# A change to a kernel

A Trainium2 kernel in raw Bass. Each change is traced through the code before it is run; then its result is given, and at the end why.

## The inputs

From the reference program:

~~~python
D_MODEL = 1024
BATCH = 1
SEQ = 256
DEPTH = 2
DEC_BATCH = 8
DEC_SEQ = 1
PAST_LEN = 2048
PAGE_SIZE = 128
MIX_DIM = 2 * D_MODEL
RWKV_DIM = MIX_DIM // 2
RWKV_HEAD = 64
RWKV_HEADS = RWKV_DIM // RWKV_HEAD
DECAY_LORA = 64
AAA_LORA = 64
GATE_LORA = 160
RWKV_PROJ = 3 * RWKV_DIM + DECAY_LORA + AAA_LORA + GATE_LORA
RWKV_GN_EPS = 64e-5
SC_DIM = MIX_DIM // 4
SC_WIDTH = 3
SC_PROJ = 3 * SC_DIM
SSM_DIM = MIX_DIM // 4
SSM_HEADDIM = 64
SSM_HEADS = SSM_DIM // SSM_HEADDIM
SSM_GROUPS = 2
SSM_STATE = 128
SSM_CONV = 4
SSM_CONV_DIM = SSM_DIM + 2 * SSM_GROUPS * SSM_STATE
SSM_PROJ = SSM_DIM + SSM_CONV_DIM + SSM_HEADS
SSD_CHUNK = 128
IN_COLS = RWKV_PROJ + SC_PROJ + SSM_PROJ
D_FF = 2816
NORM_EPS = 1e-6
kernel_name = 'hymba_rwkv7_shortconv_mamba2_macaron_step'
~~~

The reference program's inputs, by name, type and shape:

~~~text
x_prompt: float32 [1, 256, 1024]
x_sample: float32 [8, 1, 1024]
state_rwkv_shift: float32 [2, 8, 3360]
state_rwkv_wkv: float32 [2, 8, 16, 64, 64]
state_sc_buf: float32 [2, 8, 2, 512]
state_ssm_conv: float32 [2, 8, 3, 1024]
state_ssm: float32 [2, 8, 8, 64, 128]
norm_ffn1: float32 [2, 1024]
ffn1_w_in: float32 [2, 1024, 5632]
ffn1_w_out: float32 [2, 2816, 1024]
norm_mix: float32 [2, 1024]
w_in: float32 [2, 1024, 6440]
rwkv_mu: float32 [2, 3360]
rwkv_w0: float32 [2, 1024]
rwkv_w2: float32 [2, 64, 1024]
rwkv_a0: float32 [2, 1024]
rwkv_a2: float32 [2, 64, 1024]
rwkv_g2: float32 [2, 160, 1024]
rwkv_k_k: float32 [2, 1024]
rwkv_k_a: float32 [2, 1024]
rwkv_r_k: float32 [2, 16, 64]
rwkv_ln_w: float32 [2, 1024]
rwkv_ln_b: float32 [2, 1024]
sc_conv_w: float32 [2, 3, 512]
sc_norm: float32 [2, 512]
ssm_conv_w: float32 [2, 4, 1024]
ssm_conv_b: float32 [2, 1024]
ssm_dt_bias: float32 [2, 8]
ssm_A_log: float32 [2, 8]
ssm_D: float32 [2, 8]
ssm_norm: float32 [2, 512]
w_out: float32 [2, 2048, 1024]
norm_ffn2: float32 [2, 1024]
ffn2_w_in: float32 [2, 1024, 5632]
ffn2_w_out: float32 [2, 2816, 1024]
norm_final: float32 [1024]
~~~

## The kernel

This version passes the check below. Parts that the changes do not touch are left out, as marked.

~~~python
from contextlib import ExitStack
import numpy as np
import concourse.bass as bass
from concourse import mybir
F32 = mybir.dt.float32
F32R = mybir.dt.float32r
ALU = mybir.AluOpType
ACT = mybir.ActivationFunctionType
AX = mybir.AxisListType
P = 128
D = 1024
T = 256
NS = 8
N = T + NS
DEPTH = 2
KT = D // P
FF = 2816
FT = FF // P
HS = 64
RT = 8
# ... lines 21 to 28 left out
C = 64
NCH = T // C
# ... lines 31 to 37 left out
ROWS_B = (("sc_conv_w", 12), ("sc_norm", 4), ("ssm_conv_w", 32), ("ssm_conv_b", 8), ("ssm_norm", 4))
COL = {}
# ... lines 40 to 45 left out
def shape_constants():
    i = np.arange(P)
    same = (i[:, None] // C) == (i[None, :] // C)
    parts = {}
    parts["ident"] = np.eye(P)
# ... lines 51 to 61 stand in the diff
                                   np.where(i[None, :] >= i[:, None], 0.0, -1e30)], 1)
    one = np.zeros((P, 8, P))
    pair = np.zeros((P, 4, P))
    for h in range(8):
        one[h, h] = 1.0
        pair[h, h // 2, (h % 2) * HS:(h % 2 + 1) * HS] = 1.0
    parts["row8"] = one.reshape(P, -1)
    parts["pair8"] = pair.reshape(P, -1)
    parts["scan"] = np.tile((np.arange(C + 1) > 0) * 1.0, NCH)[None, :].repeat(P, 0)
    at, where = 0, {}
# ... lines 72 to 75 left out
CONST_WHERE = shape_constants()[1]
class Stage:
    def __init__(self, nc, tag):
        self.nc, self.tag, self.ctx, self.sems, self.named = nc, tag, ExitStack(), [], {}
    def __enter__(self):
        return self
    def sem(self, name):
        s = self.ctx.enter_context(self.nc.semaphore(f"{self.tag}_{name}"))
        self.sems.append(s)
        return s
    def s(self, name):
        if name not in self.named:
            self.named[name] = self.sem(name)
        return self.named[name]
    def sb(self, name, shape, dt=F32):
        return self.ctx.enter_context(self.nc.sbuf_tensor(f"{self.tag}_{name}", shape, dt))
# ... lines 92 to 99 left out
class Stream:
# ... lines 101 to 123 left out
        for (k, c0, w), src in self.pieces[p]:
# ... lines 125 to 143 left out
    def product(self, pe, n, out, x_hi, x_lo, start=True, stop=True):
        _, _, w, k = self.halves[n]
        pe.wait_ge(self.hi_ready, n + 1)
        pe.wait_ge(self.lo_ready[n % 2], n // 2 + 1)
        s = n % self.RING
        for j in range(k):
            pe.matmul(out, self.hi[:, s, j, 0:w], x_hi[:, j], start=start and j == 0, stop=False)
            pe.matmul(out, self.hi[:, s, j, 0:w], x_lo[:, j], start=False, stop=False)
            mm = pe.matmul(out, self.lo[:, s, j, 0:w], x_hi[:, j], start=False, stop=stop and j == k - 1)
        mm.then_inc(self.used, 1)
class Env:
    def const(self, name):
        at, n = CONST_WHERE[name]
        return self.cst[:, at:at + n]
# ... lines 158 to 198 left out
def ffn_stage(nc, env, layer, tag, gain, w_in, w_out):
    with Stage(nc, tag) as st:
        KP = FT // 2
# ... lines 202 to 214 left out
        ws = Stream(st, KP, pieces, halves)
# ... lines 216 to 222 left out
        IN = 2 * FT
        OUT = len(halves)
        with nc.Block() as block:
# ... lines 226 to 258 left out
            def _(dve):
# ... lines 260 to 281 left out
                for mt in range(KT):
                    c, off = mt // 2, mt % 2
# ... lines 284 to 291 left out
            def _(pe):
# ... lines 293 to 301 left out
                for n in range(IN, OUT):
                    c, kh, off = (n - IN) // 4, (n - IN) // 2 % 2, n % 2
                    mt = 2 * c + off
# ... lines 305 to 308 left out
def load_stage(nc, env, d):
    with Stage(nc, "load") as st:
        xp = st.sb("x_rows", [P, 2, D])
        xs = st.sb("x_sample_rows", [NS, D])
# ... lines 313 to 338 left out
def vector_stage(nc, env, layer, d):
    with Stage(nc, "vec") as st:
# ... lines 341 to 344 left out
        zeroed, landed = st.sem("rows_zeroed"), st.sem("rows_landed")
# ... lines 346 to 348 left out
        for which, group in ((0, ROWS_A), (1, ROWS_B)):
            for name, n in group:
                src = d[name][layer]
                at = COL[name] - which * P
                if name in ("rwkv_r_k", "sc_conv_w", "ssm_conv_w"):
                    src = src.rearrange("a b -> (a b)")
# ... lines 355 to 364 left out
        ps = env.ps
        nb = sum(n for _, n in ROWS_B)
# ... lines 367 to 420 left out
        ps = env.ps
# ... lines 422 to 469 left out
        pieces, halves, tiles = [], [], []
# ... lines 471 to 484 left out
        ws = Stream(st, KT, pieces, halves)
# ... lines 486 to 489 left out
        zeroed, prev_in, act_read = st.sem("zeroed"), st.sem("prev_in"), st.sem("act_read")
        last_in, shifted, mu_done = st.sem("last_in"), st.sem("shifted"), st.sem("shift_mu_done")
        H = len(halves)
        ps = env.ps
# ... lines 494 to 576 left out
def short_mixers_stage(nc, env, mix, layer, d):
    with Stage(nc, "ssm") as st:
        s, ps = st.s, env.ps
        ident, ones, mean = env.const("ident"), env.const("ones"), env.const("mean")
# ... lines 581 to 587 left out
        one_row, cum = st.sb("one_row", [8, T]), st.sb("cum", [8, T])
        das = st.sb("dt_sample", [8, 2 * NS])
        tok = st.sb("tok_cum_dt", [P, 4, 8])
# ... lines 591 to 605 left out
        with nc.Block() as block:
# ... lines 607 to 628 left out
            def _(pool):
# ... lines 630 to 633 left out
                for m in range(4):
                    dec = spread[:, m, 0:NS].unsqueeze(2).to_broadcast([P, NS, P])
                    pool.tensor_tensor(hst[:, m], hst[:, m], dec, ALU.mult).then_inc(s("hst_decayed"), 1)
            @block.scalar
            def _(act):
# ... lines 639 to 665 left out
                for g in range(2):
                    act.wait_ge(s("ssm_ms"), g + 1)
                    act.wait_ge(s("sc_inv"), 1)
                    act.activation(root[:, g], ps[:, 4 + g, 0:N], ACT.Sqrt, bias=env.eps[:, 0:1],
                                   scale=D / 256).then_inc(s("ssm_root"), 1)
# ... lines 671 to 694 left out
                dve.tensor_copy(tok[:], ps[:, 4, 0:32].rearrange("p (a h) -> p a h", a=4)).then_inc(s("tok_in"), 1)
# ... lines 696 to 818 left out
            def _(pe):
# ... lines 820 to 898 left out
                for q in range(7):
                    if q >= 4:
                        pe.wait_ge(s("shift_rows_done"), q - 3)
                    for i in range(4 * q, min(4 * q + 4, XT)):
                        mm = pe.transpose(ps[0:9, 4 + q % 4, (i % 4) * P:(i % 4 + 1) * P], mix.last[:, i], ident)
                    mm.then_inc(s("shift_ps"), 1)
# ... lines 905 to 913 stand in the diff
        x_added = st.sem("x_added")
        with nc.Block() as block:
            @block.sync
            def _(sp):
                for p in range(len(pieces)):
                    ws.load(sp, p)
            @block.gpsimd
            def _(pool):
                for n in range(0, len(halves), 2):
                    ws.split_lo(pool, n)
            @block.scalar
# ... lines 925 to 933 stand in the diff
                        ws.split_lo(dve, n + 1)
                        ws.split_lo(dve, n + 3)
                    dve.wait_ge(ws.used, n + 1)
                    dve.tensor_tensor(env.x[:, mt], env.ps[:, mt % 4, 0:N], env.x[:, mt], ALU.add).then_inc(x_added, 1)
# ... lines 938 to 949 stand in the diff
    mix = Mix()
    def make(ctx, name, shape, dt=F32):
        return ctx.enter_context(nc.sbuf_tensor(name, shape, dt))
    with ExitStack() as ctx:
        mix.xs = make(ctx, "xs", [P, XT, N])
        mix.last = make(ctx, "last_rows", [P, XT, 9])
        mix.ys_hi = make(ctx, "y_short_hi", [P, MT - RT, N], F32R)
        mix.ys_lo = make(ctx, "y_short_lo", [P, MT - RT, N], F32R)
        with ExitStack() as short:
            mix.sc = make(short, "sc_proj", [P, 12, N])
            mix.z = make(short, "z", [P, 4, N])
            mix.xbc = make(short, "xbc", [P, 8, 3 + N])
# ... lines 962 to 969 stand in the diff
    with ExitStack() as ctx:
        def make(name, shape, dt=F32):
            return ctx.enter_context(nc.sbuf_tensor(name, shape, dt))
        mix.kkn = make("kk_normed", [P, RT, N])
        mix.nb = make("minus_b", [P, RT, N])
        mix.cum = make("cum_decay", [P, RT, NCH, C + 1])
        mix.sws = make("decay_gate_sample", [P, RT, NS])
        mix.g = make("gate", [P, RT, N])
        mix.bonus = make("bonus", [P, RT, N])
# ... lines 979 to 981 left out
def rwkv_prepare(nc, env, mix, layer, d):
    with Stage(nc, "rprep") as st:
        s, ps = st.s, env.ps
# ... lines 985 to 992 left out
        with nc.Block() as block:
# ... lines 994 to 1000 left out
            def _(pool):
                pool.memset(gates[:, :, :, 0:1], 0.0).then_inc(s("gates_zero"), 1)
                pool.memset(lnb[:], 0.5 * float(np.log(LN_SCALE))).then_inc(s("ln_bias"), 1)
            @block.scalar
            def _(act):
                act.activation(mix.xs[0:64, 24], mix.xs[0:64, 24], ACT.Tanh).then_inc(s("lr_done"), 1)
                act.activation(mix.xs[:, 25], mix.xs[:, 25], ACT.Sigmoid).then_inc(s("lr_done"), 1)
                act.activation(mix.xs[0:32, 26], mix.xs[0:32, 26], ACT.Sigmoid).then_inc(s("lr_done"), 1)
                act.wait_ge(s("gates_zero"), 1)
                for p in range(RT):
                    w_ps, a_ps, g_ps = (ps[:, 2 * i + p % 2, 0:N] for i in range(3))
# ... lines 1012 to 1028 left out
            def _(pe):
                pe.wait_ge(s("lora_in"), 64)
                pe.wait_ge(s("lr_done"), 3)
                for p in range(RT):
                    w_ps, a_ps, g_ps = (ps[:, 2 * i + p % 2, 0:N] for i in range(3))
# ... lines 1034 to 1052 left out
            def _(dve):
# ... lines 1054 to 1059 left out
                for p in range(RT):
                    dve.tensor_tensor_scan(mix.cum[:, p].rearrange("p c t -> p (c t)"), env.const("scan"),
                                           gates[:, p].rearrange("p c t -> p (c t)"), 0.0, ALU.mult,
                                           ALU.add).then_inc(s("cum_done"), 1)
                dve.wait_ge(s("lora_read"), 3 * RT)
                for p in range(RT):
                    if p >= 2:
                        dve.wait_ge(s("k_done"), p - 1)
                    dve.tensor_scalar(fac[:, p % 2], mix.nb[:, p], env.col("rwkv_k_a", p), env.oka[:, p:p + 1],
                                      ALU.mult, ALU.add).then_inc(s("fac_done"), 1)
# ... lines 1070 to 1085 left out
                dve.tensor_tensor(mix.kkn[:], mix.kkn[:], nrm[:], ALU.mult).then_inc(s("kkn_done"), 1)
                dve.wait_ge(s("kkn_done"), 1)
                dve.scalar_tensor_tensor(out=mix.nb[:], in0=mix.kkn[:], scalar=-1.0, in1=mix.nb[:], op0=ALU.mult,
                                         op1=ALU.mult).then_inc(s("nb_done"), 1)
def rwkv_pairs(nc, env, mix, layer, d):
    LV = len(LEVELS)
    with Stage(nc, "pair") as st:
        s, ps = st.s, env.ps
# ... lines 1094 to 1113 stand in the diff
                sp.wait_ge(s("fin_in"), 2 * RT)
                sp.dma_start(d["p_wkv"][layer, 0].rearrange("(m h) i j -> (h i) m j", h=2), fin[:]).then_inc(s("stored"), 16)
                sp.wait_ge(s("stored"), 16)
            @block.gpsimd
            def _(pool):
                def weigh(p):
                    b3 = p % 3
                    pool.wait_ge(s("pq_done"), 2 * p + 2)
                    if p >= 3:
                        pool.wait_ge(s("y_ps"), p - 2)
                    c4 = lambda a: a.rearrange("p (c t) -> p c t", c=NCH)
                    dec, inv = pq[:, b3, 0], pq[:, b3, 1, :, 1:C + 1]
                    for out, x0, x1 in ((ar[:, b3, 0], mix.kkn[:, p, 0:T], dec[:, :, 0:C]),
                                        (bk[:, b3, 0], mix.nb[:, p, 0:T], inv),
# ... lines 1128 to 1151 stand in the diff
                    if p >= 3:
                        act.wait_ge(s("st_in"), 8 * (p - 2))
# ... lines 1154 to 1361 stand in the diff
        state = st.sb("sample_wkv", [P, RT, NS, HS])
        eye = st.sb("eye64", [P, HS])
        diag = st.sb("diag", [P, 2, NS, HS])
        prod, outer = st.sb("prod", [P, NS, HS]), st.sb("outer", [P, NS, HS])
        sav = st.sb("sample_sa", [P, RT, NS])
        wdec = st.sb("sample_decay", [P, RT, NS])
        dev, sq = st.sb("deviation", [P, RT, N]), st.sb("dev_sq", [P, RT, N])
        y, k, v = mix.xs[:, 0:8], mix.xs[:, 8:16], mix.xs[:, 16:24]
        ident, head = env.const("ident"), env.const("head")
# ... lines 1371 to 1373 left out
        with nc.Block() as block:
# ... lines 1375 to 1383 left out
            def _(act):
                act.activation(wdec[:], mix.sws[:], ACT.Exp, scale=-DECAY).then_inc(s("wdec_done"), 1)
                act.wait_ge(s("dev_done"), RT)
                act.activation(sq[:], dev[:], ACT.Square).then_inc(s("dev_sq"), 1)
                for m in range(RT):
                    act.wait_ge(s("var_ps"), m + 1)
# ... lines 1390 to 1398 stand in the diff
                    pe.wait_ge(s("diag_done"), n + 1)
                    if n >= 4:
                        pe.wait_ge(s("row_used"), n - 3)
                    pe.matmul(ps[:, n % 4, :], head, diag[:, n % 2].rearrange("p b j -> p (b j)"), start=True,
# ... lines 1403 to 1415 left out
            def _(dve):
                dve.tensor_tensor(eye[:], ident[:, 0:HS], ident[:, HS:P], ALU.add).then_inc(s("eye"), 1)
                dve.wait_ge(s("eye"), 1)
                dve.wait_ge(s("wdec_done"), 1)
                n = [0]
                def row_diag(vec):
# ... lines 1422 to 1424 left out
                    dve.tensor_tensor(diag[:, i % 2], eye[:].unsqueeze(1).to_broadcast([P, NS, HS]),
                                      vec.unsqueeze(2).to_broadcast([P, NS, HS]), ALU.mult).then_inc(s("diag_done"), 1)
# ... lines 1427 to 1434 left out
                for m in range(RT):
# ... lines 1436 to 1459 left out
                    dve.tensor_tensor(stt, stt, outer[:], ALU.add).then_inc(s("state_new"), 1)
# ... lines 1461 to 1466 left out
                for m in range(RT):
                    dve.wait_ge(s("mean_ps"), m + 1)
                    dve.scalar_tensor_tensor(out=dev[:, m], in0=ps[:, 4 + m % 4, 0:N], scalar=-1.0 / HS, in1=y[:, m],
                                             op0=ALU.mult, op1=ALU.add).then_inc(s("dev_done"), 1)
                dve.wait_ge(s("rstd"), 1)
                dve.tensor_tensor(dev[:], dev[:], sq[:], ALU.mult).then_inc(s("normed"), 1)
                dve.wait_ge(s("normed"), 1)
                for m in range(RT):
                    dve.tensor_scalar(dev[:, m], dev[:, m], env.col("rwkv_ln_w", m), env.col("rwkv_ln_b", m), ALU.mult,
                                      ALU.add).then_inc(s("affine"), 1)
# ... lines 1477 to 1486 stand in the diff
    "p_conv": (DEPTH, 1, 3, D), "p_ssm": (DEPTH, 1, 8, HS, P),
    "s_shift": (DEPTH, NS, RWKV_PROJ), "s_wkv": (DEPTH, NS, 16, HS, HS), "s_sc": (DEPTH, NS, 2, SC),
    "s_conv": (DEPTH, NS, 3, D), "s_ssm": (DEPTH, NS, 8, HS, P),
}
def trunk(nc, d, stages=("ffn1", "mix", "ffn2")):
    with ExitStack() as ctx:
        def sb(name, shape, dt=F32):
            return ctx.enter_context(nc.sbuf_tensor(name, shape, dt))
        env = Env()
        env.cst = sb("cst", [P, sum(n for _, n in CONST_WHERE.values())])
        env.x = sb("x", [P, KT, N])
        env.eps = sb("eps", [P, 3])
        env.cols = sb("cols", [P, NCOLS])
        env.omu = sb("one_minus_mu", [P, XT])
        env.oka = sb("one_minus_ka", [P, RT])
        env.shift = sb("shift_state", [P, XT, NS])
        env.scb = sb("sc_state", [P, ST, 2 * NS])
        env.conv = sb("conv_state", [P, 8, 3 * NS])
        env.heads = sb("ssm_heads", [8, 5])
        env.dcol = sb("ssm_d", [P, 4])
        env.ps = ctx.enter_context(nc.psum_tensor("ps", [P, 8, 512], F32))
# ... lines 1508 to 1534 left out
~~~

## The check

Each version is built for the chip and then run in the instruction-level simulator with its race detector on. The run must end, and the outputs must be finite and agree with the reference within bounds. A version can fail by a data race, a semaphore race, a deadlock, NaN or inf, wrong values, a read of memory that it has not written, or a refusal by the build. The simulator fills memory that was never written with NaN and refuses most reads of bytes that still belong to an earlier tile.

## Change 1, to the kernel above

~~~diff
--- before.py
+++ after.py
@@ -51,11 +51,12 @@
     parts["mean"] = np.full((P, P), 1.0 / D)
     parts["ones"] = np.ones((P, P))
     parts["head"] = same * 1.0
-    parts["cau"] = np.concatenate([same & (i[:, None] < i[None, :]), same & (i[:, None] <= i[None, :])], 1) * 1.0
-    parts["low"] = (same & (i[:, None] > i[None, :])) * 1.0
+    parts["cau2"] = np.concatenate([same & (i[:, None] < i[None, :]), same & (i[:, None] <= i[None, :])], 1) * 1.0
+    parts["eye64"] = np.concatenate([np.eye(C), np.eye(C)], 0)
     def level(b):
         return ((i[:, None] // (2 * b)) == (i[None, :] // (2 * b))) & (i[:, None] % (2 * b) >= b) & (i[None, :] % (2 * b) < b)
     parts["first"] = np.concatenate([level(1), level(1).T], 1) * 1.0
+    parts["first_compact"] = np.concatenate([level(1)[0:C, 0:C]] * 2, 0) * 1.0
     parts["levels"] = np.concatenate([level(b).T for b in LEVELS], 1) * 1.0
     t = np.arange(T)
     parts["neg"] = np.concatenate([np.where(t[None, :] >= i[:, None], 0.0, -1e30),
@@ -905,9 +906,12 @@
 def output_stage(nc, env, mix, layer, d):
     with Stage(nc, "out") as st:
         w = d["w_out"][layer].rearrange("(k p) c -> p k c", p=P)
+        yr_hi = st.sb("y_rwkv_hi", [P, RT, N], F32R)
+        yr_lo = st.sb("y_rwkv_lo", [P, RT, N], F32R)
+        y_hi_done, y_lo_done = st.sem("y_hi_done"), st.sem("y_lo_done")
         pieces, halves = [], []
         for c in range(KT // 2):
-            for kh in range(2):
+            for kh in (1, 0):
                 halves += [(len(pieces), off * P, P, KT) for off in range(2)]
                 pieces.append([((KT, 0, 2 * P), w[:, kh * KT:(kh + 1) * KT, c * 2 * P:(c + 1) * 2 * P])])
         ws = Stream(st, KT, pieces, halves)
@@ -925,9 +929,15 @@
             def _(act):
                 for n in range(len(halves)):
                     ws.split_hi(act, n)
+                    if n < 4:
+                        act.activation(yr_hi[:, 2 * n:2 * n + 2], mix.xs[:, 2 * n:2 * n + 2], ACT.Copy).then_inc(y_hi_done, 1)
             @block.vector
             def _(dve):
                 ws.split_lo(dve, 1)
+                for n in range(4):
+                    dve.wait_ge(y_hi_done, n + 1)
+                    dve.tensor_tensor(yr_lo[:, 2 * n:2 * n + 2], mix.xs[:, 2 * n:2 * n + 2],
+                                      yr_hi[:, 2 * n:2 * n + 2].bitcast(F32), ALU.subtract).then_inc(y_lo_done, 1)
                 for mt in range(KT):
                     n = 4 * (mt // 2) + 2 + mt % 2
                     if mt % 2 == 0:
@@ -938,12 +948,15 @@
             @block.tensor
             def _(pe):
                 for n in range(len(halves)):
-                    c, kh, off = n // 4, n // 2 % 2, n % 2
+                    c, second, off = n // 4, n // 2 % 2, n % 2
                     mt = 2 * c + off
-                    if mt >= 4 and kh == 0:
+                    if mt >= 4 and not second:
                         pe.wait_ge(x_added, mt - 3)
-                    ws.product(pe, n, env.ps[:, mt % 4, 0:N], (mix.yr_hi, mix.ys_hi)[kh], (mix.yr_lo, mix.ys_lo)[kh],
-                               start=kh == 0, stop=kh == 1)
+                    if n == 2:
+                        pe.wait_ge(y_hi_done, 4)
+                        pe.wait_ge(y_lo_done, 4)
+                    ws.product(pe, n, env.ps[:, mt % 4, 0:N], (mix.ys_hi, yr_hi)[second], (mix.ys_lo, yr_lo)[second],
+                               start=not second, stop=second == 1)
 class Mix:
     pass
 def mix_stages(nc, env, layer, d):
@@ -962,8 +975,6 @@
             mix.dt = make(short, "dt", [8, N])
             projection_stage(nc, env, mix, layer, d)
             short_mixers_stage(nc, env, mix, layer, d)
-        mix.yr_hi = make(ctx, "y_rwkv_hi", [P, RT, N], F32R)
-        mix.yr_lo = make(ctx, "y_rwkv_lo", [P, RT, N], F32R)
         rwkv_stage(nc, env, mix, layer, d)
         output_stage(nc, env, mix, layer, d)
 def rwkv_stage(nc, env, mix, layer, d):
@@ -1094,20 +1105,22 @@
         pq = st.sb("decays", [P, 3, 2, NCH, C + 1])
         ar = st.sb("a_r", [P, 3, 2, T])
         bk = st.sb("b_k", [P, 3, 2, T])
-        tok = st.sb("tok", [P, 2, 3, 2, P])
-        nbr = st.sb("n_br", [P, 2, 2, 2, 2, P])
-        akr = st.sb("ak_kr", [P, 2, 2, 2, 2, P])
-        low = st.sb("n_low", [P, 4, P])
-        lev = st.sb("n_levels", [P, 4, LV, P])
-        x = st.sb("inverse", [P, 2, 2, 4, P])
-        t1 = st.sb("n_x", [P, 4, P])
+        tok = st.sb("tok", [P, 3, 3, 2, P])
+        gm = st.sb("products", [P, 3, 4, 4, P])
+        lev = st.sb("n_levels", [P, LV, 4, P])
+        xc = st.sb("inverse", [P, 2, 2, 4, C])
+        xtb = st.sb("inverse_t", [P, 2, 4, P])
+        t1c, t1b = st.sb("n_x", [P, 4, C]), st.sb("n_x_block", [P, 4, P])
         rhs = st.sb("rhs", [P, P])
         sa = st.sb("sa", [P, 2, 2, P])
         s0 = st.sb("state", [P, P])
         fin = st.sb("final_state", [P, RT, C])
         r, k, v = mix.xs[:, 0:8], mix.xs[:, 8:16], mix.xs[:, 16:24]
-        ident, cau, lowm = env.const("ident"), env.const("cau"), env.const("low")
-        first, levels = env.const("first"), env.const("levels")
+        ident, cau = env.const("ident"), env.const("cau2")
+        first, levels, eye = env.const("first"), env.const("levels"), env.const("eye64")
+        firstc = env.const("first_compact")
+        half = (slice(0, C), slice(C, P))
+        T1B, UB, GB, CB, YB, TB, SB = 0, 1, 2, 4, 5, 6, 7
         with nc.Block() as block:
             @block.sync
             def _(sp):
@@ -1128,24 +1141,24 @@
                                         (ar[:, b3, 1], r[:, p, 0:T], dec[:, :, 1:C + 1]),
                                         (bk[:, b3, 1], k[:, p, 0:T], inv)):
                         pool.tensor_tensor(c4(out), c4(x0), x1, ALU.mult).then_inc(s("weighed"), 1)
-                pool.memset(s0[:], 0.0).then_inc(s("s0_zero"), 1)
+                pool.memset(s0[:], 0.0).then_inc(s("zeroed"), 1)
+                pool.memset(t1b[:], 0.0).then_inc(s("zeroed"), 1)
                 weigh(0)
                 for p in range(RT):
-                    pool.wait_ge(s("masked"), 6 * p + 6)
-                    nt = nbr[:, p % 2, :, :, 0].rearrange("p q c t -> p (q c) t")
-                    if p >= 2:
-                        pool.wait_ge(s("sa_ps"), 4 * (p - 1))
-                    pool.tensor_tensor(x[:, p % 2, 0], low[:], first[:, 0:P].unsqueeze(1).to_broadcast([P, 4, P]),
-                                       ALU.mult).then_inc(s("first_done"), 1)
-                    pool.tensor_tensor(x[:, p % 2, 1], nt, first[:, P:2 * P].unsqueeze(1).to_broadcast([P, 4, P]),
-                                       ALU.mult).then_inc(s("first_done"), 1)
-                    if p:
-                        pool.wait_ge(s("t1_ps"), LV * p)
-                    for i in range(LV):
-                        pool.tensor_tensor(lev[:, :, i], nt, levels[:, i * P:(i + 1) * P].unsqueeze(1).to_broadcast([P, 4, P]),
-                                           ALU.mult).then_inc(s("lev_done"), 1)
                     if p + 1 < RT:
                         weigh(p + 1)
+                    pool.wait_ge(s("masked"), 4 * p + 4)
+                    nt = gm[:, p % 3, :, 0]
+                    def level(i):
+                        if p:
+                            pool.wait_ge(s("t1_ps"), LV * (p - 1) + i + 1)
+                        pool.tensor_tensor(lev[:, i], nt, levels[:, i * P:(i + 1) * P].unsqueeze(1).to_broadcast([P, 4, P]),
+                                           ALU.mult).then_inc(s("lev_done"), 1)
+                    level(0)
+                    pool.tensor_tensor(xtb[:, p % 2], nt, first[:, P:2 * P].unsqueeze(1).to_broadcast([P, 4, P]),
+                                       ALU.mult).then_inc(s("first_done"), 1)
+                    for i in range(1, LV):
+                        level(i)
             @block.scalar
             def _(act):
                 def decays(p):
@@ -1154,208 +1167,239 @@
                         act.wait_ge(s("weighed"), 4 * (p - 2))
                     for i, sign in enumerate((-DECAY, DECAY)):
                         act.activation(pq[:, p % 3, i], mix.cum[:, p], ACT.Exp, scale=sign).then_inc(s("pq_done"), 1)
-                def tokens(p):
-                    act.wait_ge(s("tok_ps"), 2 * p + 1)
-                    if p >= 2:
-                        act.wait_ge(s("y_ps"), p - 1)
-                    act.activation(tok[:, p % 2, 0:2].rearrange("p a c f -> p (a c f)"), ps[:, 6, :],
-                                   ACT.Copy).then_inc(s("tok_in"), 1)
-                    act.wait_ge(s("tok_ps"), 2 * p + 2)
-                    act.activation(tok[:, p % 2, 2].rearrange("p c f -> p (c f)"), ps[:, 6, 0:T],
-                                   ACT.Copy).then_inc(s("tok_in"), 1)
+                def tokens(p, part):
+                    act.wait_ge(s("tok_ps"), 2 * p + part + 1)
+                    dst, w = (tok[:, p % 3, 0:2], 512) if part == 0 else (tok[:, p % 3, 2:3], T)
+                    act.activation(dst.rearrange("p a c f -> p (a c f)"), ps[:, TB, 0:w], ACT.Copy).then_inc(s("tok_in"), 1)
                 def t1_copy(p, i):
                     n = LV * p + i
                     act.wait_ge(s("t1_ps"), n + 1)
                     if n:
                         act.wait_ge(s("u_ps"), n)
-                    act.activation(t1[:].rearrange("p q t -> p (q t)"), ps[:, 0, :], ACT.Copy).then_inc(s("t1_in"), 1)
+                    act.activation(t1c[:].rearrange("p q t -> p (q t)"), ps[:, T1B, 0:4 * C], ACT.Copy).then_inc(s("t1c_in"), 1)
                 def rhs_copy(p, c):
-                    w, n = slice(C * (c % 2), C * (c % 2) + C), 4 * p + c
+                    w, n = half[c % 2], 4 * p + c
                     act.wait_ge(s("rhs_ps"), n + 1)
-                    act.activation(rhs[w], ps[w, 3, 0:P], ACT.Copy).then_inc(s("rhs_in"), 1)
+                    act.activation(rhs[w], ps[w, SB, 0:P], ACT.Copy).then_inc(s("rhs_in"), 1)
                 def sa_copy(p, c):
-                    w, n = slice(C * (c % 2), C * (c % 2) + C), 4 * p + c
+                    w, n = half[c % 2], 4 * p + c
                     act.wait_ge(s("sa_ps"), n + 1)
-                    act.activation(sa[w, p % 2, c // 2], ps[w, 4, 0:P], ACT.Copy).then_inc(s("sa_in"), 1)
+                    act.activation(sa[w, p % 2, c // 2], ps[w, TB, 0:P], ACT.Copy).then_inc(s("sa_in"), 1)
                 def state_copy(p, c):
                     n = 4 * p + c
                     act.wait_ge(s("st_ps"), n + 1)
-                    act.wait_ge(s("s0_zero"), 1)
+                    act.wait_ge(s("zeroed"), 2)
                     if p and c == 0:
                         act.wait_ge(s("fin_ps"), p)
                     for h in range(2):
-                        q = slice(C * h, C * h + C)
-                        act.activation(s0[q, q], ps[q, 7, q], ACT.Copy,
+                        q = half[h]
+                        act.activation(s0[q, q], ps[q, SB, q], ACT.Copy,
                                        scale=pq[q, p % 3, 0, c, C:C + 1]).then_inc(s("st_in"), 1)
                 def final_copy(p):
                     act.wait_ge(s("fin_ps"), p + 1)
                     for h in range(2):
-                        q = slice(C * h, C * h + C)
-                        act.activation(fin[q, p], ps[q, 7, q], ACT.Copy).then_inc(s("fin_in"), 1)
+                        q = half[h]
+                        act.activation(fin[q, p], ps[q, SB, q], ACT.Copy).then_inc(s("fin_in"), 1)
                 decays(0)
-                for p in range(RT + 1):
-                    if p < RT:
-                        tokens(p)
-                    if p + 1 < RT:
-                        decays(p + 1)
+                for g in range(RT + 2):
+                    l, c = g - 1, g - 2
                     for i in range(LV):
-                        if p < RT:
-                            t1_copy(p, i)
-                        if p and i:
-                            state_copy(p - 1, i - 1)
-                        if p and i < NCH:
-                            rhs_copy(p - 1, i)
-                            sa_copy(p - 1, i)
-                    if p:
-                        final_copy(p - 1)
+                        if 0 <= l < RT:
+                            t1_copy(l, i)
+                        if c >= 0 and i:
+                            state_copy(c, i - 1)
+                        if c >= 0 and i < NCH:
+                            rhs_copy(c, i)
+                        if g < RT and i < 2:
+                            tokens(g, i)
+                        if c >= 0 and i < NCH:
+                            sa_copy(c, i)
+                        if i == 1 and g + 1 < RT:
+                            decays(g + 1)
+                    if c >= 0:
+                        final_copy(c)
             @block.vector
             def _(dve):
-                for p in range(RT + 1):
-                    if p < RT:
-                        if p >= 2:
-                            dve.wait_ge(s("y_ps"), p - 1)
-                        if p:
-                            dve.wait_ge(s("first_done"), 2 * p)
-                        for q in range(2):
-                            dve.wait_ge(s("g_ps"), 2 * p + q + 1)
-                            two = lambda a: a.unsqueeze(1).to_broadcast([P, 2, 2 * P])
-                            for b, dst in ((0, nbr), (1, akr)):
-                                dve.tensor_tensor(dst[:, p % 2, q].rearrange("p c k t -> p c (k t)"),
-                                                  ps[:, b, :].rearrange("p (c t) -> p c t", c=2), two(cau),
-                                                  ALU.mult).then_inc(s("masked"), 1)
-                            dve.tensor_tensor(low[:, 2 * q:2 * q + 2], ps[:, 2, 0:2 * P].rearrange("p (c t) -> p c t", c=2),
-                                              lowm.unsqueeze(1).to_broadcast([P, 2, P]), ALU.mult).then_inc(s("masked"), 1)
-                        dve.wait_ge(s("first_done"), 2 * p + 2)
-                        xt = x[:, p % 2].rearrange("p a q t -> p (a q) t")
-                        dve.tensor_tensor(xt, xt, ident.unsqueeze(1).to_broadcast([P, 8, P]), ALU.add).then_inc(s("x_up"), 1)
-                        for i in range(LV):
-                            dve.wait_ge(s("x_up"), (LV + 1) * p + i + 1)
-                            dve.wait_ge(s("u_ps"), LV * p + i + 1)
-                            if i < LV - 1:
-                                dve.tensor_tensor(xt, xt, ps[:, 1:3, :].rearrange("p a (q t) -> p (a q) t", q=4),
-                                                  ALU.add).then_inc(s("x_up"), 1)
-                            else:
-                                dve.tensor_tensor(x[:, p % 2, 1], x[:, p % 2, 1],
-                                                  ps[:, 2, :].rearrange("p (q t) -> p q t", q=4), ALU.add).then_inc(s("x_up"), 1)
-                    if p:
-                        dve.wait_ge(s("y_ps"), p)
-                        dve.tensor_copy(r[:, p - 1, 0:T], ps[:, 5, 0:T]).then_inc(s("y_in"), 1)
+                def mask(p, j):
+                    dve.wait_ge(s("g_ps"), 4 * p + j + 1)
+                    if p >= 3 and j == 0:
+                        dve.wait_ge(s("y_ps"), p - 2)
+                    dve.tensor_tensor(gm[:, p % 3, j].rearrange("p (a k) t -> p a (k t)", a=2),
+                                      ps[:, GB + j % 2, :].rearrange("p (a t) -> p a t", a=2),
+                                      cau[:].unsqueeze(1).to_broadcast([P, 2, 2 * P]), ALU.mult).then_inc(s("masked"), 1)
+                def t1_block(p, i):
+                    n = LV * p + i
+                    dve.wait_ge(s("t1c_in"), n + 1)
+                    for w in half:
+                        dve.tensor_copy(t1b[w, :, w], t1c[w]).then_inc(s("t1b_in"), 1)
+                def update(p, i):
+                    n = LV * p + i
+                    dve.wait_ge(s("u_ps"), n + 1)
+                    dve.wait_ge(s("x_up"), n + p)
+                    a = 0 if i < LV - 1 else 1
+                    dst = xc[:, p % 2, a:2].rearrange("p a q t -> p (a q t)")
+                    dve.tensor_tensor(dst, dst, ps[:, UB, a * T:2 * T], ALU.add).then_inc(s("x_up"), 1)
+                    if i < LV - 1:
+                        dve.wait_ge(s("x_up"), n + p + 1)
+                        for w in half:
+                            dve.tensor_copy(xtb[w, p % 2, :, w], xc[w, p % 2, 1]).then_inc(s("xtb_up"), 1)
+                def start(p):
+                    four = lambda a: a.unsqueeze(1).to_broadcast([P, 4, C])
+                    if p >= 2:
+                        dve.wait_ge(s("sa_ps"), 4 * (p - 1))
+                    dve.wait_ge(s("c_ps"), p + 1)
+                    dve.tensor_tensor(xc[:, p % 2, 0], ps[:, CB, 0:4 * C].rearrange("p (q t) -> p q t", q=4), four(firstc),
+                                      ALU.mult).then_inc(s("start"), 1)
+                    dve.wait_ge(s("first_done"), p + 1)
+                    dve.tensor_tensor(xtb[:, p % 2], xtb[:, p % 2], ident.unsqueeze(1).to_broadcast([P, 4, P]),
+                                      ALU.add).then_inc(s("start"), 1)
+                    dve.wait_ge(s("start"), 4 * p + 1)
+                    dve.tensor_tensor(xc[:, p % 2, 0], xc[:, p % 2, 0], four(eye), ALU.add).then_inc(s("x_up"), 1)
+                    dve.wait_ge(s("start"), 4 * p + 2)
+                    for w in half:
+                        dve.tensor_copy(xc[w, p % 2, 1], xtb[w, p % 2, :, w]).then_inc(s("start"), 1)
+                dve.wait_ge(s("zeroed"), 2)
+                for g in range(RT + 2):
+                    l, c = g - 1, g - 2
+                    for i in range(LV):
+                        if 0 <= l < RT:
+                            t1_block(l, i)
+                        if g < RT and i < 4:
+                            mask(g, i)
+                        if 0 <= l < RT:
+                            update(l, i)
+                    if g < RT:
+                        start(g)
+                    if c >= 0:
+                        dve.wait_ge(s("y_ps"), c + 1)
+                        dve.tensor_copy(r[:, c, 0:T], ps[:, YB, 0:T]).then_inc(s("y_in"), 1)
             @block.tensor
             def _(pe):
-                def turn(p):
-                    pe.wait_ge(s("weighed"), 4 * p + 4)
-                    if p:
-                        pe.wait_ge(s("tok_in"), 2 * p)
-                    for i in range(2):
+                def turn(p, part):
+                    if part == 0:
+                        pe.wait_ge(s("weighed"), 4 * p + 4)
+                    if p or part:
+                        pe.wait_ge(s("tok_in"), 2 * p + part)
+                    src = [bk[:, p % 3, 0], bk[:, p % 3, 1]] if part == 0 else [v[:, p]]
+                    for i, x0 in enumerate(src):
                         for cp in range(2):
-                            mm = pe.transpose(ps[:, 6, (2 * i + cp) * P:(2 * i + cp + 1) * P],
-                                              bk[:, p % 3, i, cp * P:(cp + 1) * P], ident)
+                            at = (2 * i + cp) * P
+                            mm = pe.transpose(ps[:, TB, at:at + P], x0[:, cp * P:(cp + 1) * P], ident)
                     mm.then_inc(s("tok_ps"), 1)
-                    pe.wait_ge(s("tok_in"), 2 * p + 1)
-                    for cp in range(2):
-                        mm = pe.transpose(ps[:, 6, cp * P:(cp + 1) * P], v[:, p, cp * P:(cp + 1) * P], ident)
-                    mm.then_inc(s("tok_ps"), 1)
-                def gram(p, q):
-                    h = slice(C * q, C * q + C)
-                    if q:
-                        pe.wait_ge(s("masked"), 6 * p + 3)
-                    elif p:
-                        pe.wait_ge(s("x_up"), (LV + 1) * p)
-                    for cp in range(2):
-                        c = slice(cp * P, cp * P + P)
-                        pe.matmul(ps[:, 0, cp * T:cp * T + T], bk[h, p % 3, 0, c], ar[h, p % 3, :, c], start=True, stop=True)
-                        pe.matmul(ps[:, 1, cp * T:cp * T + T], bk[h, p % 3, 1, c], ar[h, p % 3, :, c], start=True, stop=True)
-                        mm = pe.matmul(ps[:, 2, c], ar[h, p % 3, 0, c], bk[h, p % 3, 0, c], start=True, stop=True)
-                    mm.then_inc(s("g_ps"), 1)
+                def gram(p, j):
+                    h, cp, bank = half[j // 2], j % 2, GB + j % 2
+                    c, n = slice(cp * P, cp * P + P), 4 * p + j
+                    if n >= 2:
+                        pe.wait_ge(s("masked"), n - 1)
+                    if j == 0:
+                        pe.wait_ge(s("weighed"), 4 * p + 4)
+                        if p:
+                            pe.wait_ge(s("start"), 4 * p)
+                    pe.matmul(ps[:, bank, 0:T], bk[h, p % 3, 0, c], ar[h, p % 3, :, c], start=True, stop=True)
+                    pe.matmul(ps[:, bank, T:2 * T], bk[h, p % 3, 1, c], ar[h, p % 3, :, c], start=True,
+                              stop=True).then_inc(s("g_ps"), 1)
+                    for w in range(2):
+                        t = slice(cp * P + w * C, cp * P + w * C + C)
+                        mm = pe.matmul(ps[half[w], CB, j * C:j * C + C], ar[h, p % 3, 0, t], bk[h, p % 3, 0, t], start=True,
+                                       stop=True)
+                    if j == 3:
+                        mm.then_inc(s("c_ps"), 1)
                 def level_t1(p, i):
-                    pe.wait_ge(s("x_up"), (LV + 1) * p + i + 1)
-                    pe.wait_ge(s("lev_done"), LV * p + i + 1)
-                    if i == 0:
-                        pe.wait_ge(s("masked"), 6 * p + 6)
-                    else:
-                        pe.wait_ge(s("t1_in"), LV * p + i)
+                    n = LV * p + i
+                    pe.wait_ge(s("x_up"), n + p + 1)
+                    pe.wait_ge(s("lev_done"), n + 1)
+                    if n:
+                        pe.wait_ge(s("t1c_in"), n)
                     for q in range(4):
-                        mm = pe.matmul(ps[:, 0, q * P:(q + 1) * P], lev[:, q, i], x[:, p % 2, 0, q], start=True, stop=True)
+                        mm = pe.matmul(ps[:, T1B, q * C:(q + 1) * C], lev[:, i, q], xc[:, p % 2, 0, q], start=True, stop=True)
                     mm.then_inc(s("t1_ps"), 1)
                 def level_u(p, i):
-                    pe.wait_ge(s("t1_in"), LV * p + i + 1)
+                    n = LV * p + i
+                    pe.wait_ge(s("t1c_in"), n + 1)
+                    pe.wait_ge(s("x_up"), n + p + 1)
+                    if i == 0:
+                        pe.wait_ge(s("start"), 4 * p + 4)
+                    else:
+                        pe.wait_ge(s("xtb_up"), 2 * ((LV - 1) * p + i))
+                    if i < LV - 1:
+                        for q in range(4):
+                            pe.matmul(ps[:, UB, q * C:(q + 1) * C], xtb[:, p % 2, q], t1c[:, q], start=True, stop=True)
+                    pe.wait_ge(s("t1b_in"), 2 * n + 2)
                     for q in range(4):
-                        c = slice(q * P, (q + 1) * P)
-                        if i < LV - 1:
-                            pe.matmul(ps[:, 1, c], x[:, p % 2, 1, q], t1[:, q], start=True, stop=True)
-                        mm = pe.matmul(ps[:, 2, c], t1[:, q], x[:, p % 2, 1, q], start=True, stop=True)
+                        mm = pe.matmul(ps[:, UB, T + q * C:T + (q + 1) * C], t1b[:, q], xc[:, p % 2, 1, q], start=True, stop=True)
                     mm.then_inc(s("u_ps"), 1)
                 def chunk_rhs(p, c):
-                    cp, w, n = c // 2, slice(C * (c % 2), C * (c % 2) + C), 4 * p + c
+                    cp, w, n = c // 2, half[c % 2], 4 * p + c
                     if c == 0:
                         pe.wait_ge(s("x_up"), (LV + 1) * (p + 1))
                         pe.wait_ge(s("tok_in"), 2 * p + 2)
-                    if n:
-                        pe.wait_ge(s("rhs_in"), n)
+                        if p:
+                            pe.wait_ge(s("fin_in"), 2 * p)
+                    else:
+                        pe.wait_ge(s("st_in"), 2 * n)
                     for h in range(2):
-                        f = slice(C * h, C * h + C)
-                        mm = pe.matmul(ps[w, 3, f], akr[:, p % 2, h, cp, 0, w], tok[:, p % 2, 2, cp, f], start=h == 0,
+                        f = half[h]
+                        mm = pe.matmul(ps[w, SB, f], gm[:, p % 3, 2 * h + cp, 2, w], tok[:, p % 3, 2, cp, f], start=h == 0,
                                        stop=c == 0, skip_group_check=True)
                     if c:
-                        pe.wait_ge(s("st_in"), 2 * n)
-                        mm = pe.matmul(ps[w, 3, 0:P], ar[:, p % 3, 0, c * C:c * C + C], s0[:], start=False, stop=True,
+                        mm = pe.matmul(ps[w, SB, 0:P], ar[:, p % 3, 0, c * C:c * C + C], s0[:], start=False, stop=True,
                                        skip_group_check=True)
                     mm.then_inc(s("rhs_ps"), 1)
                     if c % 2 == 0:
                         if p and c == 0:
                             pe.wait_ge(s("y_in"), p)
                         for h in range(2):
-                            f = slice(C * h, C * h + C)
-                            pe.matmul(ps[f, 5, cp * P:cp * P + P], tok[:, p % 2, 2, cp, f], akr[:, p % 2, h, cp, 1],
+                            f = half[h]
+                            pe.matmul(ps[f, YB, cp * P:cp * P + P], tok[:, p % 3, 2, cp, f], gm[:, p % 3, 2 * h + cp, 3],
                                       start=c == 0, stop=False, skip_group_check=True)
                     if c:
-                        pe.matmul(ps[:, 5, c * C:c * C + C], s0[:], ar[:, p % 3, 1, c * C:c * C + C], start=False, stop=False,
+                        pe.matmul(ps[:, YB, c * C:c * C + C], s0[:], ar[:, p % 3, 1, c * C:c * C + C], start=False, stop=False,
                                   skip_group_check=True)
                 def chunk_sa(p, c):
-                    cp, w, n = c // 2, slice(C * (c % 2), C * (c % 2) + C), 4 * p + c
+                    cp, w, n = c // 2, half[c % 2], 4 * p + c
                     pe.wait_ge(s("rhs_in"), n + 1)
-                    if n:
-                        pe.wait_ge(s("sa_in"), n)
+                    pe.wait_ge(s("tok_in"), 2 * min(p + 3, RT) if c else min(2 * (p + 2) + 1, 2 * RT))
                     for h in range(2):
-                        f = slice(C * h, C * h + C)
-                        mm = pe.matmul(ps[w, 4, f], x[w, p % 2, 1, 2 * h + cp, w], rhs[w, f], start=True, stop=True)
+                        f = half[h]
+                        mm = pe.matmul(ps[w, TB, f], xc[w, p % 2, 1, 2 * h + cp], rhs[w, f], start=True, stop=True)
                     mm.then_inc(s("sa_ps"), 1)
                 def chunk_state(p, c):
-                    cp, w, n = c // 2, slice(C * (c % 2), C * (c % 2) + C), 4 * p + c
-                    if c == 0 and p:
-                        pe.wait_ge(s("fin_in"), 2 * p)
+                    cp, w, n = c // 2, half[c % 2], 4 * p + c
                     if c:
-                        pe.matmul(ps[:, 7, 0:P], ident, s0[:], start=True, stop=False)
-                    pe.matmul(ps[:, 7, 0:P], tok[w, p % 2, 1, cp], tok[w, p % 2, 2, cp], start=c == 0, stop=False)
+                        pe.matmul(ps[:, SB, 0:P], ident, s0[:], start=True, stop=False)
+                    pe.matmul(ps[:, SB, 0:P], tok[w, p % 3, 1, cp], tok[w, p % 3, 2, cp], start=c == 0, stop=False)
                     pe.wait_ge(s("sa_in"), n + 1)
-                    pe.matmul(ps[:, 7, 0:P], tok[w, p % 2, 0, cp], sa[w, p % 2, cp], start=False,
+                    pe.matmul(ps[:, SB, 0:P], tok[w, p % 3, 0, cp], sa[w, p % 2, cp], start=False,
                               stop=True).then_inc(s("st_ps"), 1)
                     if c % 2:
                         for h in range(2):
-                            f = slice(C * h, C * h + C)
-                            mm = pe.matmul(ps[f, 5, cp * P:cp * P + P], sa[:, p % 2, cp, f], nbr[:, p % 2, h, cp, 1],
+                            f = half[h]
+                            mm = pe.matmul(ps[f, YB, cp * P:cp * P + P], sa[:, p % 2, cp, f], gm[:, p % 3, 2 * h + cp, 1],
                                            start=False, stop=c == 3, skip_group_check=True)
                         if c == 3:
                             mm.then_inc(s("y_ps"), 1)
-                for p in range(RT + 1):
-                    if p < RT:
-                        turn(p)
-                        gram(p, 0)
-                        gram(p, 1)
+                for g in range(RT + 2):
+                    l, c = g - 1, g - 2
                     for i in range(LV):
-                        if p < RT:
-                            level_t1(p, i)
-                        if p and i:
-                            chunk_state(p - 1, i - 1)
-                        if p and i < NCH:
-                            chunk_rhs(p - 1, i)
-                        if p < RT:
-                            level_u(p, i)
-                        if p and i < NCH:
-                            chunk_sa(p - 1, i)
-                    if p:
-                        pe.wait_ge(s("st_in"), 8 * p)
-                        pe.transpose(ps[:, 7, 0:P], s0[:], ident).then_inc(s("fin_ps"), 1)
+                        if 0 <= l < RT:
+                            level_t1(l, i)
+                        if c >= 0 and i:
+                            chunk_state(c, i - 1)
+                        if c >= 0 and i < NCH:
+                            chunk_rhs(c, i)
+                        if g < RT and i < 2:
+                            turn(g, i)
+                        if g < RT and i == 0:
+                            gram(g, 0)
+                        if 0 <= l < RT:
+                            level_u(l, i)
+                        if c >= 0 and i < NCH:
+                            chunk_sa(c, i)
+                        if g < RT and i < 3:
+                            gram(g, i + 1)
+                    if c >= 0:
+                        pe.wait_ge(s("st_in"), 8 * (c + 1))
+                        pe.transpose(ps[:, SB, 0:P], s0[:], ident).then_inc(s("fin_ps"), 1)
 def rwkv_finish(nc, env, mix, layer, d):
     with Stage(nc, "rfin") as st:
         s, ps = st.s, env.ps
@@ -1390,9 +1434,6 @@
                     act.activation(sq[:, m], ps[:, m % 4, 0:N], ACT.Ln, bias=env.eps[:, 1:2], scale=1.0 / HS).then_inc(s("var_ln"), 1)
                 act.wait_ge(s("var_ln"), RT)
                 act.activation(sq[:], sq[:], ACT.Exp, scale=-0.5).then_inc(s("rstd"), 1)
-                for m in range(RT):
-                    act.wait_ge(s("y_out"), m + 1)
-                    act.activation(mix.yr_hi[:, m], dev[:, m], ACT.Copy).then_inc(s("y_hi"), 1)
             @block.tensor
             def _(pe):
                 for n in range(RT * V):
@@ -1477,10 +1518,7 @@
                 dve.wait_ge(s("affine"), RT)
                 step(dve.tensor_tensor(dev[:], dev[:], mix.bonus[:], ALU.add))
                 for m in range(RT):
-                    dve.tensor_tensor(dev[:, m], dev[:, m], mix.g[:, m], ALU.mult).then_inc(s("y_out"), 1)
-                for m in range(RT):
-                    dve.wait_ge(s("y_hi"), m + 1)
-                    dve.tensor_tensor(mix.yr_lo[:, m], dev[:, m], mix.yr_hi[:, m].bitcast(F32), ALU.subtract).then_inc(s("y_lo"), 1)
+                    dve.tensor_tensor(y[:, m], dev[:, m], mix.g[:, m], ALU.mult).then_inc(s("y_out"), 1)
 OUTS = {
     "y_prompt": (1, T, D), "y_sample": (NS, 1, D),
     "p_shift": (DEPTH, 1, RWKV_PROJ), "p_wkv": (DEPTH, 1, 16, HS, HS), "p_sc": (DEPTH, 1, 2, SC),
~~~

### Trace

1. Hunks in order.
- Constants: `cau` renamed `cau2`, `low` dropped, `eye64` and `first_compact` added.
- `output_stage`: `yr_hi`/`yr_lo` become local, new `y_hi_done`/`y_lo_done`, K halves swapped to `(1, 0)`.
- `mix_stages`: the two old `yr` buffers go.
- `rwkv_pairs` buffers: `tok` and `gm` triple, `lev` level-major, compact `xc`, block `xtb`, `t1c`, `t1b`; banks T1B 0, UB 1, GB 2-3, CB 4, YB 5, TB 6, SB 7.
- Pool: `weigh(p + 1)` moves ahead, `level(i)`, `zeroed` counts 2.
- ACT, DVE, PE: a three-deep pipeline over `g`, with `l = g - 1`, `c = g - 2`.
- `rwkv_finish`: the split leaves, and the product is written to `y`.

2. Space. `tok` grows 6144 to 9216 bytes per partition. `gm` is 24576 against 16384 for `nbr` plus `akr`; `low` frees 2048; `xc` plus `xtb` equal the old `x`; `t1c` plus `t1b` add 1024. Net growth is 10240, while the moved `yr` pair frees 16896 in that stage. The constants keep their width: 128 columns out, 64 + 64 in. Space does not bind.

3. Output stage. Pieces come as kh = 1 then 0, so `second == 0` pairs with `ys` and `second == 1` with `yr`, matching the weights. Can `pe.wait_ge(y_hi_done, 4)` at n = 2 block the splitter? Products 0 and 1 have already run, so `used` reaches 2. A `split_hi(3)` that needs a ring slot gets one for any ring of two or more; the ring constant itself is left out. `yr_lo` follows `y_hi_done` on DVE, and PE waits for both counts of 4. In `rwkv_finish`, `y[:, m]` is overwritten after its readers, ordered by the `dev_done` to `affine` chain. Nothing fails here.

4. Bank TB holds token transposes and `sa`. `chunk_sa(p, 0)` waits `tok_in >= 2*(p+2)+1`, that is, part 0 of pair g drained; later chunks wait for `2*(p+3)`. `turn(g, 1)` comes after `chunk_state(c, 0)`, which waits `sa_in`. TB is ordered. Bank SB: `chunk_rhs` waits `st_in >= 2*n`, or `fin_in` for c = 0, and `chunk_sa` waits `rhs_in` before the state product. Bank UB: `level_u` waits `x_up >= n+p+1`, so the earlier update has read it. CB waits `start >= 4*p`, and GB waits `masked`.

5. `t1b`: the off-diagonal blocks come from Pool's memset, and DVE waits `zeroed >= 2`. Overwrites follow `t1c_in`, which ACT raises only after `u_ps >= n`. That is ordered. `gm[:, p % 3]` at p = 3 waits `y_ps >= 1`, the last reader of pair 0.

6. Counting `x_up`, with LV = 5 inferred from the state copies at i = 1 to 4 (`LEVELS` itself is left out). `start(p)` raises it once, at the `four(eye)` add; the other four operations raise `start`. Each of the LV updates raises it once. `start(0)` leaves 1. In round 1, `update(0,0)` makes it 2, and so on to 6; `start(1)` makes 7. In general, before `update(p, i)` the count is 6p+i+1 = n+p+1, and on its completion n+p+2.

7. Question: does `update` read `xc` safely? Its first wait is `x_up >= n + p`, one short. The preceding `u_ps >= n+1` implies PE passed `x_up >= n+p+1` in `level_u`, and for i = 0 also `start >= 4p+4`. So that read is covered by another chain.

8. Question: do the copies after it see the update? The lines are
`dve.tensor_tensor(dst, dst, ps[:, UB, a * T:2 * T], ALU.add).then_inc(s("x_up"), 1)`, then `dve.wait_ge(s("x_up"), n + p + 1)`, then `dve.tensor_copy(xtb[w, p % 2, :, w], xc[w, p % 2, 1])`. For p = 0, i = 0 the wait asks for 1, which `start(0)` supplied in round 0. The update's own increment is the one to 2. For p = 0, i = 3 it asks 4, which `update(0,2)` supplied; for p = 3, i = 1 it asks 20 while the update makes 21. The wait is never for the producing instruction.
The Trainium skill's VectorE page says the drain does not make a read after a write on the same engine safe, and that a tail just written can be read stale. `dst` is 512 columns, and `xc[..., 1]` is its second half, the tail. No other wait lies between the two. The kernel's other such pairs, `kkn_done`, `normed`, `affine`, wait for the producer. This is an unordered write and read of SBUF, met first at g = 1, i = 0.

9. ACT: `decays(g + 1)` now runs at i = 1. The unchanged lines in it are `if p >= 3:` and `act.wait_ge(s("st_in"), 8 * (p - 2))`. At g = 2 this is `decays(3)`, waiting `st_in >= 8`, all of pair 0. Pair 0 now has c = 0 in this same round. ACT has run only `state_copy(0, 0)`, so `st_in` is 2. The other copies, at i = 2 to 4, are later on ACT's own queue, and only ACT raises `st_in`. PE stops at `chunk_rhs(0, 2)`, which waits 4. ACT therefore waits on itself for ever. The old code ran pair 0's copies a round earlier. This is a certain hang, but in round 2.

10. Pool: `weigh(3)` at p = 2 waits `y_ps >= 1` and `pq_done >= 8`; the latter also hangs from step 9. Within `start`, the copies wait `4*p+2`, which does cover the `xtb` add, so the miscount is confined to `update`.

11. Weighing. Two faults stand on every schedule. The copies in `update` race with the addition before them in round 1. The ACT queue deadlocks on `st_in` in round 2. The race comes earlier in execution, and the detector is on, so an unordered access is the likely first report; if the detector passes over pairs on one engine or reports late, the hang shows instead.

Verdict before the run: it fails with a data race (chance of passing: 2 in 100).

### Result

The version failed with a data race.

~~~text
PsumBankConflict: PSUM bank conflict (core 0): PE WRITE(ps) and the earlier PE WRITE(ps) both use PSUM bank 4, partitions 0-31, and nothing orders them: the earlier instruction is PE instruction #3087 and engine PE is only synchronized with PE instructions through #3082. PSUM collision: two Tensor Engine matmuls from different row tiles (stationary operands at SBUF partitions 0 and 64, tiling mode 64x64) write the same PSUM bank quadrant (partitions 0-63 and 0-63) without ordering. The PE array runs different row tiles of one tiling mode concurrently; on trn2 this is NRT error 1004 (PSUM_COLLISION) at 4 or more fp32 columns per matmul and silently wrong sums at 1-2 columns.
Prior Instruction I-7500 :  PE Matmult out=[dt.float32@ps_set+2112:[[4096, 64], [1, 64]]] in=[dt.float32@pair_b_k_set+128:[[1536, 64], [1, 64]], dt.float32@pair_a_r_set+128:[[1536, 64], [1, 64]]] start_tensor_calc=True stop_tensor_calc=True tile_size=(64, 64) tile_position=(0, 0) 
Current Instruction I-7508 :  PE Matmult out=[dt.float32@ps_set+2176:[[4096, 64], [1, 64]]] in=[dt.float32@pair_b_k_set+98304:[[1536, 64], [1, 64]], dt.float32@pair_a_r_set+98304:[[1536, 64], [1, 64]]] start_tensor_calc=True stop_tensor_calc=True tile_size=(64, 64) tile_position=(64, 0) 
~~~

## Trying a fix

The message names two PE matmuls into PSUM bank 4, which is `CB`. The prior one writes `ps_set+2112`, column 64, so it is `gram` with j = 1, w = 0, from partition 0; the current one writes +2176, so j = 2, from partition 64. PE is synchronised through #3082 only. `masked >= 4*p+1` reaches back to j = 0, and j = 1 raises `g_ps` before its compact products. The new compact product set this off. A repair must make j = 2 wait for j = 1's last compact product: `c_ps` can be raised at j = 1 and j = 3, without another bank or semaphore. `GB` is ordered by `masked`, and `CB` between pairs by `start`. Two printed faults stand behind it: steps 7 and 8's short `x_up` counts and step 9's `decays(3)`, which waits for later copies of its own queue.

~~~diff
--- before.py
+++ after.py
@@ -1215,5 +1215,5 @@
                         if c >= 0 and i < NCH:
                             sa_copy(c, i)
-                        if i == 1 and g + 1 < RT:
+                        if i == LV - 1 and g + 1 < RT:
                             decays(g + 1)
                     if c >= 0:
@@ -1236,10 +1236,10 @@
                     n = LV * p + i
                     dve.wait_ge(s("u_ps"), n + 1)
-                    dve.wait_ge(s("x_up"), n + p)
+                    dve.wait_ge(s("x_up"), n + p + 1)
                     a = 0 if i < LV - 1 else 1
                     dst = xc[:, p % 2, a:2].rearrange("p a q t -> p (a q t)")
                     dve.tensor_tensor(dst, dst, ps[:, UB, a * T:2 * T], ALU.add).then_inc(s("x_up"), 1)
                     if i < LV - 1:
-                        dve.wait_ge(s("x_up"), n + p + 1)
+                        dve.wait_ge(s("x_up"), n + p + 2)
                         for w in half:
                             dve.tensor_copy(xtb[w, p % 2, :, w], xc[w, p % 2, 1]).then_inc(s("xtb_up"), 1)
@@ -1248,5 +1248,5 @@
                     if p >= 2:
                         dve.wait_ge(s("sa_ps"), 4 * (p - 1))
-                    dve.wait_ge(s("c_ps"), p + 1)
+                    dve.wait_ge(s("c_ps"), 2 * p + 2)
                     dve.tensor_tensor(xc[:, p % 2, 0], ps[:, CB, 0:4 * C].rearrange("p (q t) -> p q t", q=4), four(firstc),
                                       ALU.mult).then_inc(s("start"), 1)
@@ -1299,9 +1299,11 @@
                     pe.matmul(ps[:, bank, T:2 * T], bk[h, p % 3, 1, c], ar[h, p % 3, :, c], start=True,
                               stop=True).then_inc(s("g_ps"), 1)
+                    if j == 2:
+                        pe.wait_ge(s("c_ps"), 2 * p + 1)
                     for w in range(2):
                         t = slice(cp * P + w * C, cp * P + w * C + C)
                         mm = pe.matmul(ps[half[w], CB, j * C:j * C + C], ar[h, p % 3, 0, t], bk[h, p % 3, 0, t], start=True,
                                        stop=True)
-                    if j == 3:
+                    if j % 2:
                         mm.then_inc(s("c_ps"), 1)
                 def level_t1(p, i):
~~~

The row switch now waits for `c_ps` 2p+1, and `start(p)` for 2p+2, which gram 3 raises. `x_up` stands at n+p+1 before an update and n+p+2 after it. At i = LV - 1 the fourth state copy is already issued, so `decays(3)` finds its 8; Pool, PE and DVE need nothing from it earlier in that round. No buffer grows. The remaining risk is a further fault in the shared banks or the left-out lines. Chance of passing: 82 in 100.

The patched version passed the check.

The run confirms the patch as a whole on the check; the patched version was not run on a chip. It cures the conflict: j = 2's compact products wait for j = 1's. The `masked` wait reached back only to the product of j = 0 that raises `g_ps`, so j = 0's own compact products, which come after it, were unordered too; the new wait covers them, since matmuls complete in program order. The `x_up` and `decays` hunks were not tested alone. Of the two `x_up` waits, only the one after the addition was a fault. The one before it, step 7's, was short but covered through `u_ps`, as step 7 says, so raising it adds no order that was missing. Moving `decays(g + 1)` to `i == LV - 1` gives up its place ahead of the later level copies, and Pool's `weigh(g + 1)`, with the `level` calls behind it, now waits for that later point.

## Why change 1 failed

The deciding rule is in the Trainium skill's PSUM page and in the message: matmuls from different row tiles of one tiling mode must not write one bank × quadrant at once, and software has to order them. The page measured error 1004 for such writes at 4 or more columns, and these have 64; whether these two would overlap on the chip was not run. Formerly `masked >= 6 * p + 3` separated `gram(p, 0)` from `gram(p, 1)`, all three banks included.

The trace in hindsight. Right outcome, wrong cause: step 8's DVE race was forecast, while the report is a PE bank conflict in `gram`. Step 4 dismissed the place with "CB waits `start >= 4*p`", an order between pairs only. Step 11's "Two faults stand on every schedule" misses this third one. It rightly puts step 8's race before the hang, but the reported conflict is at p = 0, g = 0, before step 8's g = 1.

Steps 8 and 9 recount correctly as further faults, but no run showed either: the wait was one short, and `decays(3)` needed `st_in` 8 with 2 reached. The patched version has neither: it waits `n + p + 2`, and calls `decays(g + 1)` at `i == LV - 1`, after `state_copy(c, i - 1)`. Step 6 inferred LV = 5 from the state copies, `LEVELS` being left out, and the fourth copy's place rests on that; step 3 left the ring open.

To carry over. When matmuls from different row tiles, such as those on the two 64-partition operand halves here, are packed into one PSUM bank, list each one's row tile and output quadrants. Where two different row tiles of one tiling mode write the same quadrant, require that the later one is ordered after the earlier one's completion, inside a pair as well as between pairs.
